# A change to a kernel

A Trainium2 kernel in Tile for eight cores. Each change is traced through the code before it is run; then its result is given, and at the end why.

## The inputs

From the reference program:

~~~python
D_MODEL = 1024
BATCH = 1
SEQ = 256
DEPTH = 2
CTX_LEN = 256
GRID_W = 64
N_HEADS = 8
QK_NOPE_DIM = 128
QK_ROPE_DIM = 64
V_HEAD_DIM = 128
Q_LORA_RANK = 256
KV_LORA_RANK = 256
ROPE_BASE = 10000.0
Q_BLOCK = 128
MLA_SCALE = (QK_NOPE_DIM + QK_ROPE_DIM) ** -0.5
MLA_WIDTH = N_HEADS * V_HEAD_DIM
S5_WIDTH = 1024
S5_GROUP = 16
S5_GROUPS = S5_WIDTH // S5_GROUP
S5_STATE = 64
DT_MIN = 1e-3
DT_MAX = 1e-1
D_FF = 2816
FFN_RESIDUAL_WEIGHT = 0.5
N_ADA = 9
EPS = 1e-6
IN_SPLITS = (Q_LORA_RANK, KV_LORA_RANK, QK_ROPE_DIM, S5_WIDTH, D_MODEL)
IN_COLS = Q_LORA_RANK + KV_LORA_RANK + QK_ROPE_DIM + S5_WIDTH + 2 * D_MODEL
kernel_name = "hybrid_mla_s5_macaron_dit"
~~~

The reference program's inputs, by name, type and shape, before any split over the cores:

~~~text
x: bfloat16 [1, 256, 1024]
c: bfloat16 [1, 1024]
ctx: bfloat16 [1, 256, 1024]
c_ctx: bfloat16 [1024]
ada_w: bfloat16 [2, 1024, 9216]
ada_b: bfloat16 [2, 9216]
norm_pre: bfloat16 [2, 3, 1024]
norm_post: bfloat16 [2, 3, 1024]
ffn_w_gate: bfloat16 [2, 2, 1024, 2816]
ffn_w_up: bfloat16 [2, 2, 1024, 2816]
ffn_w_down: bfloat16 [2, 2, 2816, 1024]
w_in: bfloat16 [2, 1024, 3648]
q_norm: bfloat16 [2, 256]
w_uq: bfloat16 [2, 256, 1536]
kv_norm: bfloat16 [2, 256]
w_ukv: bfloat16 [2, 256, 2048]
w_o_mla: bfloat16 [2, 1024, 1024]
s5_a_re: bfloat16 [2, 2, 64, 64]
s5_a_im: bfloat16 [2, 2, 64, 64]
s5_log_dt: bfloat16 [2, 2, 64]
s5_b_re: bfloat16 [2, 2, 64, 64, 16]
s5_b_im: bfloat16 [2, 2, 64, 64, 16]
s5_c_re: bfloat16 [2, 2, 64, 16, 64]
s5_c_im: bfloat16 [2, 2, 64, 16, 64]
s5_d: bfloat16 [2, 1024]
glu_w: bfloat16 [2, 1024, 1024]
glu_b: bfloat16 [2, 1024]
w_o_s5: bfloat16 [2, 1024, 1024]
w_out: bfloat16 [2, 1024, 1024]
~~~

## The kernel

This version passes the check below. Parts that the changes do not touch are left out, as marked.

~~~python
import math
import ml_dtypes
import numpy as np
import concourse.bass as bass
import concourse.tile as tile
from concourse import mybir
BF = mybir.dt.bfloat16
F32 = mybir.dt.float32
F16 = mybir.dt.float16
I32 = mybir.dt.int32
AF = mybir.ActivationFunctionType
OP = mybir.AluOpType
AX = mybir.AxisListType
PSUM = bass.MemoryType.PSUM
GROUPS = [list(range(8))]
ALL = ("core_a", "core_b", "hbm")
P = 128
DEPTH = 2
# ... lines 19 to 22 left out
T = 32
N = 256
NCH = 32
# ... lines 26 to 47 left out
def _tables():
# ... lines 49 to 59 left out
    ident = np.eye(128)
# ... lines 61 to 69 left out
def kernel(tc: tile.TileContext, ins: dict, outs: list) -> None:
    nc = tc.nc
    out = outs[0]
    V, S, G, PE, SY = nc.vector, nc.scalar, nc.gpsimd, nc.tensor, nc.sync
# ... lines 74 to 77 left out
    with es:
        cp = es.enter_context(tc.tile_pool(name="cst", bufs=1))
        wp = es.enter_context(tc.tile_pool(name="wts", bufs=1))
        fp = es.enter_context(tc.tile_pool(name="ffw", bufs=2))
        xp = es.enter_context(tc.tile_pool(name="xch", bufs=1))
        ap_ = es.enter_context(tc.tile_pool(name="act", bufs=1))
        s5p = es.enter_context(tc.tile_pool(name="s5w", bufs=1))
        pp = es.enter_context(tc.tile_pool(name="ps", bufs=6, space=PSUM))
        ps_ = es.enter_context(tc.tile_pool(name="pst", bufs=2, space=PSUM))
# ... lines 87 to 91 left out
        def sm_ps(name):
            return ps_.tile([P, 512], F32, name=name, tag="sm")
        cbf_h = const("cbf", np.concatenate([ident_np, np.ones((128, 128)), _eps_rows(bf)], 1).astype(bf))
        pid = SY.partition_id()
# ... lines 96 to 115 stand in the diff
        LDEP = mybir.DependencyInfo(mybir.DependencyClass.Sync, mybir.DependencyReason.DATA)
        def push(key, dst, src, us):
            LQ.append((key, dst, src, us))
        def pop(after=None):
            key, dst, src, us = LQ.pop(0)
            if dst is None:
                src()
                return 0.0
            ins_ = SY.dma_start(out=dst, in_=src)
            if after is not None:
                tc.add_manual_dep(ins_.ins, after.ins.name, LDEP, reason="load behind a send")
            return us
        def release(quota, after):
            while LQ and quota > 0.3:
                quota -= pop(after)
        def need(key):
            while any(e[0] == key for e in LQ):
                pop()
        adapair = wp.tile([P, 8, 1024], BF, name="adapair", tag="wout")
# ... lines 135 to 160 left out
        def load_mixer(l):
# ... lines 162 to 168 left out
            for i, base in enumerate((576, 1600, 2624)):
                for h in range(2):
                    push(key, w["ugg"][:, i, 4 * h:4 * h + 4], win[:, 4 * h:4 * h + 4, bass.ds(pid * 128 + base, 128)], 0.75)
            w["uq"] = wp.tile([P, 2, 256], BF, name="wuq", tag="wuq")
            push(key, w["uq"][:, :, 0:192], ins["w_uq"][l].rearrange("(k p) c -> p k c", p=P), 0.3)
            w["ukv"] = wp.tile([P, 2, 256], BF, name="wukv", tag="wukv")
            push(key, w["ukv"][:], ins["w_ukv"][l].rearrange("(k p) c -> p k c", p=P), 0.4)
            wk = wp.tile([P, 8, 256], BF, name="wk", tag="wk")
            src = w["lat"][:, :, 512:576]
            def derive():
                V.tensor_copy(wk[:, :, 0:128].rearrange("p k (h c) -> p k h c", h=2), src.unsqueeze(2).to_broadcast([P, 8, 2, 64]))
                sv = src.rearrange("p k (a b c) -> p k a b c", a=2, b=2)
                for h in range(2):
                    dv = wk[:, :, 128 + 64 * h:192 + 64 * h].rearrange("p k (a b c) -> p k a b c", a=2, b=2)
                    for b in range(2):
                        V.tensor_copy(dv[:, :, :, b], sv[:, :, :, 1 - b])
            def derive_q():
                sv = w["uq"][:, :, 128:192].rearrange("p k (a b c) -> p k a b c", a=2, b=2)
                dv = w["uq"][:, :, 192:256].rearrange("p k (a b c) -> p k a b c", a=2, b=2)
                for b in range(2):
                    V.tensor_copy(dv[:, :, :, b], sv[:, :, :, 1 - b])
# ... lines 190 to 207 stand in the diff
        ffw = {}
        ffw[0, 0] = load_ffn(0, 0)
        pop()
        pop()
        SY.dma_start(out=rowsA[48:120, :], in_=adb[0])
        SY.dma_start(out=rowsA[0:48, :], in_=ins["norm_pre"].rearrange("l s (k p) -> (l s k) p", p=P))
        need(("ffn", 0, 0))
        SY.dma_start(out=rowsD[0:16, :], in_=ins["s5_a_re"].rearrange("l d (q g) n -> (l d q) (g n)", g=2))
        SY.dma_start(out=rowsD[16:32, :], in_=ins["s5_a_im"].rearrange("l d (q g) n -> (l d q) (g n)", g=2))
        SY.dma_start(out=ldt[:], in_=ins["s5_log_dt"].rearrange("l d (q g) -> (l d q) g", g=2))
        SY.dma_start(out=rowsD[32:34, :], in_=ins["glu_b"][:])
        SY.dma_start(out=rowsD[34:36, :], in_=ins["s5_d"][:])
        def turned(src, n, name):
            t = cp.tile([P, n], F32, name=name)
            ps = ps_.tile([P, P], BF, name="tps", tag="sm")
            PE.transpose(ps[:, 0:n], src, ident[0:n, 0:n])
# ... lines 224 to 226 left out
        for s in ("c", "x"):
            X[s] = ap_.tile([P, 8, T], F32, name=f"X{s}", tag=f"X{s}", bufs=2)
# ... lines 229 to 233 left out
        def exchange(dst, src, stream, quota=1.6, **pat):
            with tc.collective(replica_groups=GROUPS, shared_outs=[dst], sems=1, stream=stream) as cc:
                (recv,) = cc.sems
                n = cc.remote_dma_broadcast_einops(dst, src, remote_sem=recv, **pat)
                trig = cc.last_trigger
                cc.wait_inc(recv, n, acquire=[dst])
# ... lines 240 to 243 left out
        def mod_send(l, sub):
            need(("ada", l, sub))
            w = adaw[l, sub]
            mps = sm_ps("mps")
            mv = mps[:, 0:6].rearrange("p (i v) -> p i v", v=2)
            for i in range(3):
                for k in range(8):
                    PE.matmul(mv[:, i], w[:, k, 128 * i:128 * i + 128], silc[:, k], start=(k == 0), stop=(k == 7))
            msend = ap_.tile([P, 3, 2], F32, name="msend", tag="msend")
            V.tensor_scalar(msend[:], mv, 0.5, None, OP.mult)
            mrecv = cp.tile([P, 24, 2], F32, name=f"mrecv{l}{sub}")
            exchange(mrecv[:].rearrange("p (r i) v -> p r (i v)", r=8), msend[:].rearrange("p i v -> p (i v)"), "mod", 0,
                     repeat="R p f -> S p R f")
            return mrecv
        def mod_use(l, sub, mrecv, which=("c", "x")):
            bias = adab[l][:, 24 * sub:24 * sub + 24]
            mt = mrecv[:].rearrange("p (m k) v -> p m k v", m=3)
            for s in which:
                if l == 1 and s == "c" and sub == 2:
                    continue
                vi = ("x", "c").index(s)
                md = cp.tile([P, 24], F32, name=f"M{l}{s}{sub}")
                V.tensor_tensor(md[:], mrecv[:, :, vi], bias, OP.add)
                A = cp.tile([P, 8], F32, name=f"A{l}{s}{sub}")
                V.scalar_tensor_tensor(A[:], md[:, 8:16], 1.0, npre8[:, l, sub], OP.add, OP.mult)
                mods[l, s, sub] = [A, md[:, 0:8], md[:, 16:24], None]
# ... lines 270 to 308 left out
        def enter(l, s, sub):
            A, B = mods[l, s, sub][0:2]
# ... lines 311 to 317 left out
            V.tensor_tensor(h[:], xa[:], bk(B), OP.add)
            H[s] = h
            HR[s] = gather_h(h, s)
        def tail(l, s, sub, make, e, nxt):
# ... lines 322 to 330 left out
            xn = ap_.tile([P, 8, T], F32, name=f"X{s}", tag=f"X{s}", bufs=2)
            V.tensor_tensor(xn[:], X[s][:], yg[:], OP.add)
            X[s] = xn
            if nxt is not None:
                yield from enter(nxt[0], s, nxt[1])
# ... lines 336 to 348 stand in the diff
            h = xp.tile([P, 8, T], F16, name="hs", tag="hs" + s)
            V.tensor_tensor(h[:], X[s][:], bt(rt[:]), OP.mult)
            HR[s] = gather_h(h, s)
        def modulate(s):
# ... lines 353 to 359 stand in the diff
            wg, wu, wd = ffw[l, f]
            act = ap_.tile([P, 3, N], BF, name="act", tag="act" + s)
            for m in range(3):
                mw = 128 if m < 2 else 96
                gu = mm_ps("gu")
                for i, wt in enumerate((wg, wu)):
                    for k in range(8):
                        mi = PE.matmul(gu[0:mw, 256 * i:256 * i + 256], wt[:, k, 128 * m:128 * m + mw], hr[:, :, k, :],
                                  start=(k == 0), stop=(k == 7))
                    if i == 0:
                        sg = ap_.tile([P, N], BF, name="sg", tag="sg", bufs=2)
                        S.activation(sg[0:mw], gu[0:mw, 0:256], AF.Silu)
                        fill(0.9)
# ... lines 373 to 375 left out
                fill(0.9)
                yield
            need(("ffd", l, f))
            snd = xp.tile([P, 8, 8, T], BF, name="snd", tag="snd" + s)
            for m2 in range(4):
                dps = mm_ps("dps")
                for j in range(2):
                    dm = 2 * m2 + j
                    for k in range(3):
                        kw = 128 if k < 2 else 96
                        PE.matmul(dps[:, 256 * j:256 * j + 256], wd[0:kw, k, 128 * dm:128 * dm + 128], act[0:kw, k],
                                  start=(k == 0), stop=(k == 2))
                dst = snd[:, :, 2 * m2:2 * m2 + 2, :].rearrange("p s m t -> p m s t")
                src = dps[:].rearrange("p (m s t) -> p m s t", m=2, s=8)
                if m2 < 3:
                    (V.tensor_copy if m2 == 1 else S.copy)(dst, src)
                    fill(0.5)
                    yield
                else:
                    V.tensor_copy(dst[:, 0], src[:, 0])
                    S.copy(dst[:, 1], src[:, 1])
# ... lines 397 to 399 left out
        def summed(s):
            def make():
                yps = sm_ps("yps")
                for r in range(8):
# ... lines 404 to 420 stand in the diff
        def s5_load(l):
            b = s5p.tile([P, 2, 8, 16], BF, name="s5b", tag=f"s5b{l}")
            c = s5p.tile([P, 2, 2, 64], BF, name="s5c", tag=f"s5c{l}")
            for i, nm in enumerate(("re", "im")):
# ... lines 425 to 436 stand in the diff
            ki = s5p.tile([P, 512], I32, name="ki", tag="s5q4")
            kf = s5p.tile([P, 512], F32, name="kf", tag="s5q5")
            a2 = s5p.tile([P, 512], F32, name="ang2", tag="s5q3")
            c = 0.25 + w / 1900
            V.tensor_scalar(ki[:, 0:w], ang, 1.0 / (2 * math.pi), None, OP.mult)
# ... lines 442 to 444 left out
            V.scalar_tensor_tensor(ang, kf[:, 0:w], -2 * math.pi, ang, OP.mult, OP.add)
# ... lines 446 to 449 left out
            V.tensor_scalar(a2[:, 0:w], ang, 1.5707, -2 * math.pi, OP.is_gt, OP.mult)
            yield c
            V.scalar_tensor_tensor(a2[:, 0:w], ang, math.pi / 2, a2[:, 0:w], OP.add, OP.add)
            S.activation(dst_c, a2[:, 0:w], AF.Sin)
            yield 2 * c
        f72 = lambda t: t.rearrange("p a b -> p (a b)")
# ... lines 456 to 461 stand in the diff
        ldtT = s5p.tile([P, 16], F32, name="ldtT")
        def s5_first():
            late["D"] = turned(rowsD[:], 36, "colD")
            are, aim = late["D"][:, 0:16], late["D"][:, 16:32]
            ldt2 = s5p.tile([16, 2, 64], BF, name="ldt2", tag="s5q3")
            V.tensor_copy(ldt2[:], ldt[:].unsqueeze(2).to_broadcast([16, 2, 64]))
            tps3 = ps_.tile([P, 16], BF, name="tps3", tag="sm")
            PE.transpose(tps3[:], ldt2[:].rearrange("p g n -> p (g n)"), ident[0:16, 0:16])
            V.tensor_copy(ldtT[:], tps3[:])
            dt, r, th, t1 = [sm[:, i] for i in range(4)]
# ... lines 472 to 474 left out
            rt = s5p.tile([P, 9, 16], F32, name="s5rt", tag="s5q3")
            tb = taus[:, 0:9].unsqueeze(2).to_broadcast([P, 9, 16])
            V.tensor_tensor(rt[:], r.unsqueeze(1).to_broadcast([P, 9, 16]), tb, OP.mult)
# ... lines 478 to 483 stand in the diff
            yield from sincos(f72(pw[:, 1]), f72(pw[:, 0]), f72(at[:]), 144)
            V.tensor_scalar(t2, t1, -1.0, 1.0, OP.mult, OP.add)
            V.reciprocal(t3, t2)
            V.scalar_tensor_tensor(em1, t1, 2.0, t3, OP.mult, OP.mult)
            V.tensor_scalar(er, em1, 1.0, None, OP.add)
            yield 0.9
            S.activation(s2, at[:, 1], AF.Sin, scale=0.5)
            V.tensor_tensor(t2, are, are, OP.mult)
            V.tensor_tensor(t3, aim, aim, OP.mult)
            V.tensor_tensor(t2, t2, t3, OP.add)
            V.reciprocal(den, t2)
            yield 0.9
            V.tensor_tensor(t1, s2, s2, OP.mult)
            V.scalar_tensor_tensor(t1, t1, -2.0, er, OP.mult, OP.mult)
            V.tensor_tensor(nr, t1, em1, OP.add)
            V.tensor_tensor(ni, er, pw[:, 1, 1], OP.mult)
            yield 0.9
            V.tensor_tensor(t1, nr, are, OP.mult)
            V.tensor_tensor(t2, ni, aim, OP.mult)
            V.tensor_tensor(t1, t1, t2, OP.add)
            V.tensor_tensor(fr, t1, den, OP.mult)
            yield 0.9
            V.tensor_tensor(t1, ni, are, OP.mult)
            V.tensor_tensor(t2, nr, aim, OP.mult)
            V.tensor_tensor(t1, t1, t2, OP.subtract)
            V.tensor_tensor(fi, t1, den, OP.mult)
# ... lines 510 to 516 stand in the diff
                br, bi = [s5raw[l][0][:, i].rearrange("p a c -> p c a") for i in range(2)]
                frb = fr[:, 8 * l:8 * l + 8].unsqueeze(1).to_broadcast([P, 16, 8])
                fib = fi[:, 8 * l:8 * l + 8].unsqueeze(1).to_broadcast([P, 16, 8])
                o = slice(8 * l, 8 * l + 8)
                V.tensor_tensor(bt1[:], br, frb, OP.mult)
                V.tensor_tensor(bt2[:], bi, fib, OP.mult)
                V.tensor_tensor(Bd[:, 0, :, o], bt1[:], bt2[:], OP.subtract)
                yield 0.6
                V.tensor_tensor(bt1[:], br, fib, OP.mult)
# ... lines 526 to 537 stand in the diff
            yield 0.6
            rot = s5p.tile([P, 2, 8, 64], BF, name="s5rot", tag="s5rot")
            yield from sincos(f72(rot[:, 1]), f72(rot[:, 0]), f72(ph[:]), 512)
            rho = s5p.tile([P, 8, 32], F32, name="s5rho", tag="s5rho")
            V.tensor_copy(rho[:], mag[:, 8, 8 * l:8 * l + 8].unsqueeze(2).to_broadcast([P, 8, 32]))
# ... lines 543 to 609 stand in the diff
                        if h == 0:
                            S.copy(K0[o, d, o], kv[o, 0, o])
                            S.copy(Kb[o, d, 1:4, o], kv[o, 1:4, o])
                        else:
                            S.copy(Kb[o, d, 4:8, o], kv[o, :, o])
# ... lines 615 to 622 stand in the diff
        qrow = cp.tile([P, 1], F32, name="qrow")
        qtab_h = const("qtab", qt_np.astype(bf))
        ktab_h = const("ktab", np.stack([kc_np, ks_np], 1).astype(bf))
        qtab = cp.tile([P, N], BF, name="qtab")
        ktab = cp.tile([P, 2, T], BF, name="ktab")
        def late_consts():
            SY.dma_start(out=qmask[:], in_=qm_h[:])
            SY.dma_start(out=qrow[:], in_=qrow_h[:])
            SY.dma_start(out=qtab[:], in_=qtab_h[:])
            SY.dma_start(out=ktab[:], in_=ktab_h[:][:, :, bass.ds(pid * T, T)])
        def mixer(l):
# ... lines 634 to 641 left out
            u = ap_.tile([P, 2, N], BF, name="u", tag="u", bufs=1)
# ... lines 643 to 685 left out
            def inputs(s):
                si = segs.index(s)
                ups = mm_ps("ups")
                for k in range(8):
                    PE.matmul(ups[:, 0:N], w["ugg"][:, 0, k], hr[s][:, :, k, :], start=(k == 0), stop=(k == 7))
                S.copy(u[:, si], ups[:, 0:N])
                for q in range(4):
                    V.tensor_scalar(um[:, q, si], u[:, si], qmask[:, q:q + 1], None, OP.mult)
            def gates(s):
                gps = mm_ps("gps")
                for i in range(2):
                    for k in range(8):
                        mi = PE.matmul(gps[:, N * i:N * i + N], w["ugg"][:, 1 + i, k], hr[s][:, :, k, :], start=(k == 0), stop=(k == 7))
                release(1.2, mi)
                gt = ap_.tile([P, 2, N], BF, name="gt", tag="gt" + s, bufs=1)
                S.activation(gt[:].rearrange("p a n -> p (a n)"), gps[:], AF.Tanh, scale=0.5)
                gate[s] = gt
# ... lines 703 to 709 stand in the diff
                Win = s5w[l]["Win"]
                if i == 0:
                    st["b"] = mm_ps("bri")
                    st["bs"] = s5p.tile([P, 2, 8, NCH], BF, name="bs", tag="s5q3")
                si = segs.index(s)
                for d in range(2):
                    for q in range(4):
                        c0 = 256 * i + NCH * (4 * d + q)
                        for j in range(8):
                            uv = um[:, q, si].rearrange("p (k j) -> p k j", j=8)[:, :, j]
                            if d == 1:
                                uv = uv[:, ::-1]
                            mi = PE.matmul(st["b"][:, c0:c0 + NCH], Win[:, d, i, j], uv, start=(j == 0), stop=(j == 7))
# ... lines 723 to 728 stand in the diff
                kk = cols(s)
                r12 = s5p.tile([P, 2, 8, NCH], BF, name="r12", tag="s5q4")
                r34 = s5p.tile([P, 2, 8, NCH], BF, name="r34", tag="s5q5")
                cs = rot[:, :, :, kk]
                b4 = [P, 2, 8, NCH]
                V.tensor_tensor(r12[:], bs[:, 0].unsqueeze(1).to_broadcast(b4), cs, OP.mult)
# ... lines 735 to 741 stand in the diff
                V.tensor_tensor(x2[:], r34[:, 1], r12[:, 1], OP.subtract)
                yield
                if s == "x":
                    for i, xx in enumerate((x1, x2)):
                        cr = ap_.tile([P, 8], F32, name="carry", tag=f"carry{i}")
                        V.tensor_tensor(cr[:], rho[:, :, 1], z[:, 0, i, :, NCH - 1], OP.mult)
                        yield
                        V.tensor_tensor(xx[:, :, 0], xx[:, :, 0], cr[:], OP.add)
# ... lines 750 to 752 left out
                for i, xx in enumerate((x1, x2)):
                    V.tensor_tensor_scan(fl(z[:, si, i]), fl(rho[:]), fl(xx[:]), 0.0, OP.mult, OP.add)
                    yield
                j0 = NCH - 1 if last and s == "c" else 0
                n = NCH - j0 if s == "c" else NCH - 1
                k0 = kk.start + j0
                cs = rot[:, :, :, k0:k0 + n]
                b4 = [P, 2, 8, n]
                p12, p34 = r12[:, :, :, 0:n], r34[:, :, :, 0:n]
                V.tensor_tensor(p12, z[:, si, 0, :, j0:j0 + n].unsqueeze(1).to_broadcast(b4), cs, OP.mult)
                yield
                V.tensor_tensor(p34, z[:, si, 1, :, j0:j0 + n].unsqueeze(1).to_broadcast(b4), cs[:, ::-1], OP.mult)
                yield
                V.tensor_tensor(so[:, 0, :, k0 + 1:k0 + 1 + n], p12[:, 0], p34[:, 0], OP.subtract)
                yield
# ... lines 768 to 774 stand in the diff
                uv = u[:, si].rearrange("p (k j) -> p k j", j=8)
                PE.matmul(yps[:, 0:N], Kb[:, 0, 0], u[:, si], start=True, stop=False, **mmk)
                for d in range(2):
                    for tau in range(1, 8):
                        if d == 0:
                            PE.matmul(yv[:, :, tau:8], Kb[:, 0, tau], uv[:, :, 0:8 - tau], start=False, stop=False, **mmk)
                        else:
                            mi = PE.matmul(yv[:, :, 0:8 - tau], Kb[:, 1, tau], uv[:, :, tau:8], start=False, stop=False, **mmk)
# ... lines 783 to 789 stand in the diff
                    for i in range(2):
                        for d in range(2):
                            sv = so[:, i, 4 * d + q, cols(s)]
                            if d == 1:
                                sv = sv[:, ::-1]
# ... lines 795 to 801 stand in the diff
                g1 = ap_.tile([P, N], F32, name="g1", tag="g1")
                S.activation(g1[:], yv1, AF.Square)
                V.tensor_scalar(g1[:], g1[:], 0.044715, 1.0, OP.mult, OP.add)
                V.tensor_tensor(g1[:], g1[:], yv1, OP.mult)
                S.activation(g1[:], g1[:], AF.Tanh, scale=0.7978845608028654)
                zt = xp.tile([P, N], BF, name="zt", tag="zt" + s)
                V.scalar_tensor_tensor(zt[:], g1[:], 1.0, yv1, OP.add, OP.mult)
# ... lines 809 to 812 left out
            def keys(s):
                si = segs.index(s)
                kps = mm_ps("knp")
                for k in range(2):
                    PE.matmul(kps[:, 0:N], w["ukv"][:, k, 0:128], lat[s][:, 2 + k], start=(k == 0), stop=(k == 1))
                for c2 in range(2):
                    for k in range(2):
                        PE.matmul(kps[:, N + 128 * c2:N + 128 * c2 + 128], lat[s][:, 2 + k, 128 * c2:128 * c2 + 128], w["ukv"][:, k, 128:256],
# ... lines 821 to 823 left out
            def queries(s):
                if "dq" not in st:
                    w["derive_q"]()
                    st["dq"] = True
                qps = mm_ps("qps")
                for i in range(2):
                    for k in range(2):
                        PE.matmul(qps[:, N * i:N * i + N], w["uq"][:, k, 128 * i:128 * i + 128], lat[s][:, k], start=(k == 0), stop=(k == 1))
                qn = ap_.tile([P, 2, N], F16, name="qn", tag="qn", bufs=1)
                S.copy(qn[:, 0], qps[:, 0:N])
                if s == "x":
                    V.tensor_tensor(qn[:, 1], qps[:, N:2 * N], qtab[:], OP.mult)
                else:
                    V.tensor_scalar(qn[:, 1], qps[:, N:2 * N], qrow[:, 0:1], None, OP.mult)
                kq[s] = qn
# ... lines 839 to 858 left out
            def attend(s):
                nk = 2 if s == "c" else 4
                pT = ap_.tile([P, 4, N], BF, name="pT", tag="pT", bufs=1)
                for qc, (pe, dg) in enumerate(att[s]):
# ... lines 863 to 865 left out
                    dst = pT[:, 0:nk, 128 * qc:128 * qc + 128]
                    src = tp[:, 0:128 * nk].rearrange("p (c q) -> p c q", c=nk)
# ... lines 868 to 883 left out
            def glu(s):
# ... lines 885 to 897 left out
            def mla_out(s):
                yp = mm_ps("yp")
                for r in range(8):
                    PE.matmul(yp[:, 0:N], w["omla"][:, r], orc[s][:, r], start=(r == 0), stop=(r == 7))
                ya = ap_.tile([P, N], F32, name="ya", tag="ya" + s)
                V.scalar_tensor_tensor(ya[:], gate[s][:, 0], 1.0, yp[:, 0:N], OP.add, OP.mult)
                st["ya", s] = ya
            def s5_out(s):
                yp = mm_ps("yp2")
                for r in range(8):
                    PE.matmul(yp[:, 0:N], w["os5"][:, r], zzr[s][:, r], start=(r == 0), stop=(r == 7))
                yb = ap_.tile([P, N], F32, name="yb", tag="g1")
                V.scalar_tensor_tensor(yb[:], gate[s][:, 1], 1.0, yp[:, 0:N], OP.add, OP.mult)
                ysn = xp.tile([P, 8, T], BF, name="ysn", tag="ysn" + s)
                V.scalar_tensor_tensor(ysn[:].rearrange("p s t -> p (s t)"), yb[:], 0.25, st["ya", s][:], OP.mult, OP.add)
                yr = xp.tile([P, 8, T], BF, name="yr", tag="yr" + s)
                exchange(yr[:], ysn[:], "s" + s, rearrange="R p S t -> S p R t")
# ... lines 915 to 920 stand in the diff
                            PE.matmul(wps[:, T * mo:T * mo + T], w["out"][:, r, 128 * mo:128 * mo + 128], yrc[s][:, r], start=(r == 0), stop=(r == 7))
                    return wps[:, 0:256]
                return make
# ... lines 924 to 929 left out
        def weave(pattern, **gens):
            for ch in pattern:
                next(gens[ch], None)
            run(*gens.values())
        ENG = mybir.EngineType
        with tc.manual_schedule(engines={ENG.PE, ENG.Activation, ENG.DVE}):
            colC = turned(rowsC[:], 16, "colC")
            silt = cp.tile([P, 16], F32, name="silt")
            S.activation(silt[:], colC[:], AF.Tanh, scale=0.5)
            silc = cp.tile([P, 8, 2], BF, name="silc")
# ... lines 940 to 942 left out
            for k in range(8):
                PE.transpose(xps[:, k], xin[:, 128 * k:128 * k + 128], ident[0:64, 0:64])
# ... lines 945 to 947 left out
            mr00 = mod_send(0, 0)
# ... lines 949 to 953 left out
            need(("ffd", 0, 0))
            SY.dma_start(out=rowsB[0:72, :], in_=adb[1])
            SY.dma_start(out=rowsB[72:120, :], in_=ins["norm_post"].rearrange("l s (k p) -> (l s k) p", p=P))
            SY.dma_start(out=rowsB[120:124, :], in_=ins["q_norm"].rearrange("l (i p) -> (l i) p", p=P))
            SY.dma_start(out=rowsB[124:128, :], in_=ins["kv_norm"].rearrange("l (i p) -> (l i) p", p=P))
            s5raw = {l: s5_load(l) for l in range(DEPTH)}
            adaw[0, 1] = load_ada(0, 1)
            need(("ada", 0, 1))
            late_consts()
# ... lines 963 to 970 stand in the diff
            colB = turned(rowsB[:], P, "colB")
            adab[1] = colB[:, 0:72]
# ... lines 973 to 976 left out
            next(kx)
            mr01 = mod_send(0, 1)
            next(kx)
            next(kx)
            tc_ = tail(0, "c", 0, summed("c"), 0, (0, 1))
            next(tc_)
            next(kx)
            mod_use(0, 1, mr01)
            next(tc_)
            next(kx)
            next(kx)
            next(kx)
            next(tc_, None)
# ... lines 990 to 997 stand in the diff
            m.inputs("c")
            tx = tail(0, "x", 0, summed("x"), 0, (0, 1))
            next(tx)
            m.states("c", 0)
            next(tx)
            m.states("c", 1)
# ... lines 1004 to 1016 stand in the diff
            m.attend("c")
            sx = m.scan("x")
# ... lines 1019 to 1022 left out
            m.queries("x")
            m.intra("x")
            m.glu("c")
# ... lines 1026 to 1029 left out
            m.s5_out("c")
# ... lines 1031 to 1033 left out
            next(tc_)
            m.glu("x")
            next(tc_)
            m.mla_out("x")
            run(tc_)
# ... lines 1039 to 1045 stand in the diff
            next(kc)
# ... lines 1047 to 1053 stand in the diff
            weave("kkktktkkktkk", k=core(1, 0, "c"), t=tail(0, "x", 2, summed("x"), 0, (1, 0)))
            mod_use(1, 1, mr11)
            weave("kkktktkkktkk", k=core(1, 0, "x"), t=tail(1, "c", 0, summed("c"), 0, (1, 1)))
            mr12 = mod_send(1, 2)
            mod_use(1, 2, mr12, ("x",))
# ... lines 1059 to 1063 left out
            next(tx)
            m.states("c", 0)
            next(tx)
# ... lines 1067 to 1096 left out
        of = xp.tile([P, 8, 256], BF, name="of", tag="hrc")
# ... lines 1098 to 1100 left out
~~~

## The check

Each version is built for the chip and then run in the instruction-level simulator with its race detector on. The run must end, and the outputs must be finite and agree with the reference within bounds. A version can fail by a data race, a semaphore race, a deadlock, NaN or inf, wrong values, a read of memory that it has not written, or a refusal by the build. The simulator fills memory that was never written with NaN and refuses most reads of bytes that still belong to an earlier tile. Tile gives a tile its slot at its first write; tiles of one tag take their slots in the order in which the code first writes them, while other ready work may be reordered; a deadlock over slots is found when the kernel is built.

## Change 1, to the kernel above

~~~diff
--- before.py
+++ after.py
@@ -96,20 +96,28 @@
         warm = cp.tile([P, 1], F32, name="warm")
         V.memset(warm[:], 0.0)
         S.activation(warm[:], warm[:], AF.Tanh)
+        CA = s5p.tile([P, 2, 9, 2, 16, 8], BF, name="s5CA")
+        PT = s5p.tile([P, 8, 2, 16, 8], BF, name="s5PT")
+        Bm = s5p.tile([P, 2, 8, 2, 16], BF, name="s5Bm")
+        Kb = s5p.tile([P, 2, 8, P], BF, name="s5Kb")
+        G.memset(CA[:], 0.0)
+        V.memset(PT[:], 0.0)
+        V.memset(Bm[:], 0.0)
+        V.memset(Kb[:], 0.0)
         rowsA = cp.tile([P, P], BF, name="rowsA")
         rowsB = cp.tile([P, P], BF, name="rowsB")
         rowsC = cp.tile([16, P], BF, name="rowsC")
         rowsD = cp.tile([36, P], BF, name="rowsD")
         V.memset(rowsA[:], 0.0)
+        cbf = cp.tile([P, 352], BF, name="cbf")
+        S.dma_start(out=cbf[:], in_=cbf_h[:])
         S.dma_start(out=rowsC[0:8, :], in_=ins["c"].rearrange("o (k p) -> (o k) p", p=P))
         S.dma_start(out=rowsC[8:16, :], in_=ins["c_ctx"].rearrange("(k p) -> k p", p=P))
-        cbf = cp.tile([P, 352], BF, name="cbf")
-        S.dma_start(out=cbf[:], in_=cbf_h[:])
         ident, ones = cbf[:, 0:128], cbf[:, 128:256]
         epst = cbf[:, 256:352].rearrange("p (e t) -> p e t", e=3)
         xin = xp.tile([2 * T, 1024], BF, name="xin", tag="os")
-        S.dma_start(out=xin[0:T, :], in_=ins["ctx"][0])
-        S.dma_start(out=xin[T:2 * T, :], in_=ins["x"][0])
+        SY.dma_start(out=xin[0:T, :], in_=ins["ctx"][0])
+        SY.dma_start(out=xin[T:2 * T, :], in_=ins["x"][0])
         adb = ins["ada_b"].rearrange("l (i p) -> l i p", p=P)
         ldt = cp.tile([16, 2], BF, name="ldt")
         LQ = []
@@ -190,18 +198,19 @@
             w["derive"], w["derive_q"] = derive, derive_q
             w["wk"] = wk
             return w
-        def load_mixer2(l):
+        def load_mixer2(l, part):
             w = mixw[l]
-            key2 = ("mix2", l)
-            for nm, src_ in (("omla", "w_o_mla"), ("glu", "glu_w"), ("os5", "w_o_s5")):
-                w[nm] = wp.tile([P, 8, 128], BF, name="w" + nm, tag="w" + nm)
-                v = ins[src_][l].rearrange("(k p) c -> p k c", p=P)
-                for h in range(2):
-                    push(key2, w[nm][:, 4 * h:4 * h + 4], v[:, 4 * h:4 * h + 4], 0.75)
-            w["out"] = wp.tile([P, 8, 1024], BF, name="wout", tag="wout")
-            v = ins["w_out"][l].rearrange("(k p) c -> p k c", p=P)
-            for k in range(8):
-                push(key2, w["out"][:, k], v[:, k], 0.8)
+            if part == 0:
+                for nm, src_ in (("omla", "w_o_mla"), ("glu", "glu_w"), ("os5", "w_o_s5")):
+                    w[nm] = wp.tile([P, 8, 128], BF, name="w" + nm, tag="w" + nm)
+                    v = ins[src_][l].rearrange("(k p) c -> p k c", p=P)
+                    for h in range(2):
+                        push(("mix2", l), w[nm][:, 4 * h:4 * h + 4], v[:, 4 * h:4 * h + 4], 0.75)
+            else:
+                w["out"] = wp.tile([P, 8, 1024], BF, name="wout", tag="wout")
+                v = ins["w_out"][l].rearrange("(k p) c -> p k c", p=P)
+                for k in range(8):
+                    push(("out", l), w["out"][:, k], v[:, k], 0.8)
         adaw = {}
         adaw[0, 0] = load_ada(0, 0)
         need(("ada", 0, 0))
@@ -336,13 +345,14 @@
         FQ = []
         def fill(us):
             while FQ and us > 0:
-                c = next(FQ[0], None)
+                c = next(FQ[0][1], None)
                 if c is None:
                     FQ.pop(0)
                 else:
                     us -= c
-        def drain_fill():
-            fill(1e9)
+        def drain(name):
+            while any(e[0] == name for e in FQ):
+                fill(0.01)
         late = {}
         def start(s):
             rt = norm_in(s)
@@ -353,7 +363,10 @@
             A, B = mods[0, s, 0][0:2]
             for k in range(8):
                 hk = HR[s][:, :, k, :]
-                V.tensor_scalar(hk, hk, A[:, k:k + 1], B[:, k:k + 1], OP.mult, OP.add)
+                if k % 2 == 0:
+                    V.tensor_scalar(hk, hk, A[:, k:k + 1], B[:, k:k + 1], OP.mult, OP.add)
+                else:
+                    S.activation(hk, hk, AF.Identity, bias=B[:, k:k + 1], scale=A[:, k:k + 1])
         def core(l, f, s):
             need(("ffn", l, f))
             hr = HR[s]
@@ -404,17 +417,6 @@
                     PE.matmul(yps[:, 0:256], ident, RC[s][:, r], start=(r == 0), stop=(r == 7))
                 return yps[:, 0:256]
             return make
-        FQ = []
-        def fill(us):
-            while FQ and us > 0:
-                c = next(FQ[0], None)
-                if c is None:
-                    FQ.pop(0)
-                else:
-                    us -= c
-        def drain_fill():
-            fill(1e9)
-        late = {}
         mixw = {}
         s5w = {}
         E = V
@@ -425,12 +427,6 @@
                 SY.dma_start(out=b[:, i], in_=ins["s5_b_" + nm][l].rearrange("d (q g) n c -> (g n) (d q) c", g=2))
                 SY.dma_start(out=c[:, i], in_=ins["s5_c_" + nm][l].rearrange("d g c n -> (g c) d n"))
             return b, c
-        CA = s5p.tile([P, 2, 2, 9, 4, 2, 16], BF, name="s5CA")
-        Bm = s5p.tile([P, 2, 2, 4, 2, 16], BF, name="s5Bm")
-        Kb = s5p.tile([P, 2, 8, P], BF, name="s5Kb")
-        G.memset(CA[:], 0.0)
-        G.memset(Bm[:], 0.0)
-        G.memset(Kb[:], 0.0)
         taus = s5p.tile([P, 64], F32, name="taus")
         G.iota(taus[:], pattern=[[1, 64]], base=0, channel_multiplier=0, allow_small_or_imprecise_dtypes=True)
         def sincos(dst_s, dst_c, ang, w):
@@ -456,6 +452,7 @@
         sm = s5p.tile([P, 16, 16], F32, name="s5sm")
         pw = s5p.tile([P, 2, 9, 16], F32, name="s5pw")
         pwb = s5p.tile([P, 2, 9, 16], BF, name="s5pwb")
+        pwr = s5p.tile([P, 2, 8, 2, 2, 4], BF, name="s5pwr")
         mag = s5p.tile([P, 9, 16], F32, name="s5mag")
         at = s5p.tile([P, 9, 16], F32, name="s5at")
         Bd = s5p.tile([P, 2, 16, 16], BF, name="s5B")
@@ -478,6 +475,7 @@
             V.tensor_tensor(at[:], th.unsqueeze(1).to_broadcast([P, 9, 16]), tb, OP.mult)
             S.activation(mag[:], rt[:], AF.Exp)
             S.activation(t1, r, AF.Tanh, scale=0.5)
+            S.activation(warm[:], warm[:], AF.Silu)
         def s5_early():
             are, aim = late["D"][:, 0:16], late["D"][:, 16:32]
             (dt, r, th, t1, t2, t3, em1, er, s2, nr, ni, den, fr, fi) = [sm[:, i] for i in range(14)]
@@ -510,7 +508,11 @@
             yield 0.9
             V.tensor_tensor(pwb[:, 0], pw[:, 0], mag[:], OP.mult)
             V.tensor_tensor(pwb[:, 1], pw[:, 1], mag[:], OP.mult)
-            yield 0.4
+            for d in range(2):
+                src = pwb[:, :, 0:8].rearrange("p i t (l d q) -> p i t l d q", l=2, d=2)[:, :, :, :, d]
+                for i in range(2):
+                    V.tensor_copy(pwr[:, i, :, :, d], src[:, i, ::-1] if d == 0 else src[:, i])
+            yield 1.0
             bt1 = s5p.tile([P, 16, 8], F32, name="s5bt1", tag="s5q4")
             bt2 = s5p.tile([P, 16, 8], F32, name="s5bt2", tag="s5q5")
             for l in range(DEPTH):
@@ -526,12 +528,35 @@
                 V.tensor_tensor(bt2[:], bi, frb, OP.mult)
                 V.tensor_tensor(Bd[:, 1, :, o], bt1[:], bt2[:], OP.add)
                 yield 0.6
-        def s5_params(l):
-            c = s5raw[l][1]
+        def s5_in(l):
             w = s5w[l] = {}
-            Win = s5p.tile([P, 2, 2, 8, P], BF, name="s5Win", tag="s5Win")
-            PT = s5p.tile([P, 2, 8, 4, 2, 16], BF, name="s5PT", tag="s5PT")
-            G.memset(PT[:], 0.0)
+            Win = w["Win"] = s5p.tile([P, 2, 2, 8, P], BF, name="s5Win", tag="s5Win")
+            lo = slice(8 * l, 8 * l + 8)
+            b4 = [P, 4, 16, 8]
+            for i in range(2):
+                for jh in range(2):
+                    js = slice(4 * jh, 4 * jh + 4)
+                    pr, pi = [pwr[:, a, js, l].rearrange("p t d q -> p t (d q)").unsqueeze(2).to_broadcast(b4) for a in range(2)]
+                    bR, bI = [Bd[:, a, :, lo].unsqueeze(1).to_broadcast(b4) for a in range(2)]
+                    e1 = s5p.tile([P, 5, 16, 8], BF, name="s5e1", tag="s5e1")
+                    e2 = s5p.tile([P, 5, 16, 8], BF, name="s5e2", tag="s5e2")
+                    V.tensor_tensor(e1[:, 0:4], pr, bR if i == 0 else bI, OP.mult)
+                    V.tensor_tensor(e2[:, 0:4], pi, bI if i == 0 else bR, OP.mult)
+                    yield 0.7
+                    for h in range(2):
+                        o = slice(64 * h, 64 * h + 64)
+                        V.tensor_tensor(PT[o, js, h], e1[o, 0:4], e2[o, 0:4], OP.subtract if i == 0 else OP.add)
+                    yield 9.0
+                    for d in range(2):
+                        wps = ps_.tile([P, 4, P], F32, name="wps", tag="sm")
+                        for j4 in range(4):
+                            for q in range(4):
+                                PE.matmul(wps[32 * q:32 * q + 32, j4], PT[:, 4 * jh + j4, :, :, 4 * d + q].rearrange("p g c -> p (g c)"),
+                                          ident, start=True, stop=True, tile_position=(0, 32 * q), skip_group_check=True)
+                        (V.tensor_copy if d else S.copy)(Win[:, d, i, js], wps[:])
+                    yield 0.5
+        def s5_rot(l):
+            w = s5w[l]
             ph = s5p.tile([P, 8, 64], F32, name="s5ph", tag="s5ph")
             V.tensor_tensor(ph[:], at[:, 8, 8 * l:8 * l + 8].unsqueeze(2).to_broadcast([P, 8, 64]),
                             taus[:].unsqueeze(1).to_broadcast([P, 8, 64]), OP.mult)
@@ -543,67 +568,51 @@
             V.memset(rho[:, :, 0:1], 0.0)
             w["rot"], w["rho"] = rot, rho
             yield 0.4
+        def s5_out(l):
+            c = s5raw[l][1]
+            lo = slice(8 * l, 8 * l + 8)
             cdup = s5p.tile([P, 2, 2, 2, 64], BF, name="s5cd", tag="s5q4")
             V.tensor_copy(cdup[:], c[:].unsqueeze(3).to_broadcast([P, 2, 2, 2, 64]))
-            CT = s5p.tile([P, 2, 2, 16, 4], BF, name="s5CT", tag="s5CT")
-            for d in range(2):
-                for i in range(2):
-                    cps = ps_.tile([P, P], BF, name="cps", tag="sm")
-                    PE.transpose(cps[:], cdup[:, i, d].rearrange("p u n -> p (u n)"), ident)
-                    cv = cps[:].rearrange("p (q g c) -> p q g c", q=4, g=2)
-                    S.copy(CT[0:64, i, d].rearrange("p c q -> p q c"), cv[0:64, :, 0])
-                    S.copy(CT[64:128, i, d].rearrange("p c q -> p q c"), cv[64:128, :, 1])
-                yield 0.3
-            def scatter(dst, src, scale):
+            for h in range(2):
+                o = slice(64 * h, 64 * h + 64)
+                V.tensor_copy(Bm[o, :, :, h], Bd[o, :, :, lo].rearrange("p i c a -> p i a c"))
+            CT = s5p.tile([P, 2, 16, 8], BF, name="s5CT", tag="s5CT")
+            yield 9.0
+            cps = ps_.tile([P, 2, 2, P], BF, name="cps", tag="sm")
+            for i in range(2):
+                for d in range(2):
+                    PE.transpose(cps[:, i, d], cdup[:, i, d].rearrange("p u n -> p (u n)"), ident)
+            for i in range(2):
+                cv = cps[:, i].rearrange("p d (q g c) -> p (d q) g c", q=4, g=2)
                 for h in range(2):
                     o = slice(64 * h, 64 * h + 64)
-                    S.activation(dst[o, :, :, h], src[o].rearrange("p t c q -> p t q c"), AF.Copy, scale=scale)
-            for d in range(2):
-                lo = 8 * l + 4 * d
-                pr = pwb[:, 0, :, lo:lo + 4].unsqueeze(2).to_broadcast([P, 9, 16, 4])
-                pi = pwb[:, 1, :, lo:lo + 4].unsqueeze(2).to_broadcast([P, 9, 16, 4])
-                cr = CT[:, 0, d].unsqueeze(1).to_broadcast([P, 9, 16, 4])
-                ci = CT[:, 1, d].unsqueeze(1).to_broadcast([P, 9, 16, 4])
-                bR, bI = Bd[:, 0, :, lo:lo + 4], Bd[:, 1, :, lo:lo + 4]
-                for h in range(2):
-                    S.copy(Bm[64 * h:64 * h + 64, d, 0, :, h], bR[64 * h:64 * h + 64].rearrange("p c q -> p q c"))
-                    S.copy(Bm[64 * h:64 * h + 64, d, 1, :, h], bI[64 * h:64 * h + 64].rearrange("p c q -> p q c"))
-                prj, pij = pwb[:, 0, 0:8, lo:lo + 4], pwb[:, 1, 0:8, lo:lo + 4]
-                if d == 0:
-                    prj, pij = prj[:, ::-1], pij[:, ::-1]
-                prj = prj.unsqueeze(2).to_broadcast([P, 8, 16, 4])
-                pij = pij.unsqueeze(2).to_broadcast([P, 8, 16, 4])
-                bRb = bR.unsqueeze(1).to_broadcast([P, 8, 16, 4])
-                bIb = bI.unsqueeze(1).to_broadcast([P, 8, 16, 4])
-                for n, dst, x0, y0, x1, y1, op, sc in (
-                        (9, CA[:, d, 0], pr, cr, pi, ci, OP.subtract, 1.0),
-                        (9, CA[:, d, 1], pr, ci, pi, cr, OP.add, -1.0),
-                        (8, PT[:, 0], prj, bRb, pij, bIb, OP.subtract, 1.0),
-                        (8, PT[:, 1], prj, bIb, pij, bRb, OP.add, 1.0)):
-                    e1 = s5p.tile([P, 9, 16, 4], BF, name="s5e1", tag="s5e1", bufs=2)
-                    e2 = s5p.tile([P, 9, 16, 4], BF, name="s5e2", tag="s5e2")
-                    V.tensor_tensor(e1[:, 0:n], x0, y0, OP.mult)
-                    yield 0.4
-                    V.tensor_tensor(e2[:, 0:n], x1, y1, OP.mult)
-                    yield 0.5
-                    V.tensor_tensor(e1[:, 0:n], e1[:, 0:n], e2[:, 0:n], op)
-                    scatter(dst, e1[:, 0:n], sc)
-                    yield 0.4
-                for i in range(2):
-                    for jh in range(2):
-                        wps = ps_.tile([P, 4, P], BF, name="wps", tag="sm")
-                        for j4 in range(4):
-                            PE.transpose(wps[:, j4], PT[:, i, 4 * jh + j4].rearrange("p q g c -> p (q g c)"), ident)
-                        V.tensor_copy(Win[:, d, i, 4 * jh:4 * jh + 4], wps[:])
-                        yield 0.4
-            K0 = s5p.tile([P, 2, P], BF, name="s5K0", tag="s5e1", bufs=2)
+                    S.activation(CT[o, i].rearrange("p c a -> p a c"), cv[o, :, h], AF.Copy, scale=1.0 - 2.0 * i)
+            yield 0.3
+            for i in range(2):
+                for t0, n in ((0, 4), (4, 5)):
+                    ts = slice(t0, t0 + n)
+                    b4 = [P, n, 16, 8]
+                    pr, pi = [pwb[:, a, ts, lo].unsqueeze(2).to_broadcast(b4) for a in range(2)]
+                    cr, ci = [CT[:, a].unsqueeze(1).to_broadcast(b4) for a in range(2)]
+                    e1 = s5p.tile([P, 5, 16, 8], BF, name="s5e1", tag="s5e1")
+                    e2 = s5p.tile([P, 5, 16, 8], BF, name="s5e2", tag="s5e2")
+                    V.tensor_tensor(e1[:, 0:n], pr, cr if i == 0 else ci, OP.mult)
+                    V.tensor_tensor(e2[:, 0:n], pi, ci if i == 0 else cr, OP.mult)
+                    yield 0.8
+                    for h in range(2):
+                        o = slice(64 * h, 64 * h + 64)
+                        V.tensor_tensor(CA[o, i, ts, h], e1[o, 0:n], e2[o, 0:n], OP.add if i == 0 else OP.subtract)
+                    yield 0.8
+            yield 9.0
+            K0 = s5p.tile([P, 2, P], BF, name="s5K0", tag="s5K0")
             V.memset(K0[:], 0.0)
             for d in range(2):
+                dq = slice(4 * d, 4 * d + 4)
                 for h in range(2):
                     kps = sm_ps("kps")
                     for i in range(2):
-                        PE.matmul(kps[:], Bm[:, d, i].rearrange("p q g c -> p (q g c)"),
-                                  CA[:, d, i, 4 * h:4 * h + 4].rearrange("p a q g c -> p (a q g c)"), start=(i == 0), stop=(i == 1))
+                        PE.matmul(kps[:], Bm[:, i, dq].rearrange("p q g c -> p (q g c)"),
+                                  CA[:, i, 4 * h:4 * h + 4, :, :, dq].rearrange("p a g c q -> p a q (g c)"), start=(i == 0), stop=(i == 1))
                     kv = kps[:].rearrange("p (a m) -> p a m", a=4)
                     for q in range(4):
                         o = slice(32 * q, 32 * q + 32)
@@ -615,8 +624,9 @@
                     yield 0.2
             V.tensor_tensor(K0[:, 0], K0[:, 0], K0[:, 1], OP.add)
             V.scalar_tensor_tensor(Kb[:, 0, 0], ident, late["D"][:, 34 + l:35 + l], K0[:, 0], OP.mult, OP.add)
-            w["CA"], w["Win"], w["Kb"] = CA, Win, Kb
             yield 0.4
+        def s5_all(l):
+            return [(("in", l), s5_in(l)), (("rot", l), s5_rot(l)), (("out", l), s5_out(l))]
         qmask = cp.tile([P, 4], F32, name="qmask")
         qm_h = const("qm", (np.arange(128)[:, None] // 32 == np.arange(4)[None, :]).astype(np.float32))
         qrow_h = const("qrow", (np.arange(128)[:, None] < 64).astype(np.float32))
@@ -703,7 +713,7 @@
             cols = lambda s: slice(NCH * segs.index(s), NCH * segs.index(s) + NCH)
             def states(s, i):
                 if "b" not in st:
-                    drain_fill()
+                    drain(("in", l))
                     st["z"] = s5p.tile([P, 2, 2, 8, NCH], BF, name="z12", tag="s5ph")
                     st["so"] = s5p.tile([P, 2, 8, 64], BF, name="so", tag="so")
                     G.memset(st["so"][:, :, :, 0:1], 0.0)
@@ -723,6 +733,7 @@
                 release(1.2, mi)
                 S.copy(st["bs"][:, i].rearrange("p a k -> p (a k)"), st["b"][:, 256 * i:256 * i + 256])
             def scan(s):
+                drain(("rot", l))
                 sw = s5w[l]
                 rot, rho = sw["rot"], sw["rho"]
                 z, so, bs = st["z"], st["so"], st["bs"]
@@ -735,7 +746,7 @@
                 yield
                 V.tensor_tensor(r34[:], bs[:, 1].unsqueeze(1).to_broadcast(b4), cs[:, ::-1], OP.mult)
                 yield
-                x1 = s5p.tile([P, 8, NCH], F32, name="x1", tag="s5e1", bufs=2)
+                x1 = s5p.tile([P, 8, NCH], F32, name="x1", tag="s5e1")
                 x2 = s5p.tile([P, 8, NCH], F32, name="x2", tag="s5e2")
                 V.tensor_tensor(x1[:], r12[:, 0], r34[:, 0], OP.add)
                 yield
@@ -768,7 +779,7 @@
                 V.tensor_tensor(so[:, 1, :, k0 + 1:k0 + 1 + n], p12[:, 1], p34[:, 1], OP.add)
             mmk = dict(skip_group_check=True)
             def intra(s):
-                Kb = s5w[l]["Kb"]
+                drain(("out", l))
                 si = segs.index(s)
                 yps = mm_ps("s5y")
                 yv = yps[:, 0:N].rearrange("p (k j) -> p k j", j=8)
@@ -783,7 +794,6 @@
                 release(1.2, mi)
                 st["yps", s] = yps
             def readout(s):
-                CA = s5w[l]["CA"]
                 so, yps = st["so"], st["yps", s]
                 yv = yps[:, 0:N].rearrange("p (k j) -> p k j", j=8)
                 for q in range(4):
@@ -795,7 +805,7 @@
                             for t in range(8):
                                 tau = t + 1 if d == 0 else 8 - t
                                 PE.matmul(yv[32 * q:32 * q + 32, :, t],
-                                          CA[:, d, i, tau, q].rearrange("p g c -> p (g c)"), sv, start=False,
+                                          CA[:, i, tau, :, :, 4 * d + q].rearrange("p g c -> p (g c)"), sv, start=False,
                                           stop=(d == 1 and i == 1 and t == 7), tile_position=(0, 32 * q), **mmk)
             def gelu(s):
                 yv1 = st["yps", s][:, 0:N]
@@ -915,6 +925,7 @@
                 yrc[s] = yr
             def mixed(s):
                 def make():
+                    need(("out", l))
                     wps = sm_ps("wops")
                     for mo in range(8):
                         for r in range(8):
@@ -963,8 +974,8 @@
             mixw[0] = load_mixer(0)
             release(3.6, None)
             adaw[0, 2] = load_ada(0, 2)
-            FQ += [s5_early(), s5_params(0)]
-            fill(2.0)
+            FQ += [("early", s5_early())] + s5_all(0)
+            fill(1.0)
             mod_use(0, 0, mr00)
             modulate("c")
             run(core(0, 0, "c"))
@@ -990,8 +1001,7 @@
             m = mixer(0)
             run(tc_, kx)
             m.latents("c")
-            mr02 = mod_send(0, 2)
-            load_mixer2(0)
+            load_mixer2(0, 0)
             ffw[0, 1] = load_ffn(0, 1)
             adaw[1, 0] = load_ada(1, 0)
             fill(3.0)
@@ -1004,13 +1014,15 @@
             m.keys("c")
             weave("ssxssssssss", s=m.scan("c"), x=tx)
             m.gates("c")
+            mr02 = mod_send(0, 2)
+            load_mixer2(0, 1)
+            m.queries("c")
             m.intra("c")
-            m.queries("c")
-            mod_use(0, 2, mr02)
             m.latents("x")
             m.scores("c")
             m.readout("c")
             m.gelu("c")
+            mod_use(0, 2, mr02)
             m.inputs("x")
             m.states("x", 0)
             m.states("x", 1)
@@ -1039,7 +1051,7 @@
             mr10 = mod_send(1, 0)
             adaw[1, 1] = load_ada(1, 1)
             ffw[1, 0] = load_ffn(1, 0)
-            FQ.append(s5_params(1))
+            FQ += s5_all(1)
             kc = core(0, 1, "c")
             m.s5_out("x")
             next(kc)
@@ -1047,7 +1059,8 @@
             weave("tktktkkkkkk", k=kc, t=tail(0, "x", 1, m.mixed("x"), 1, (0, 2)))
             mod_use(1, 0, mr10)
             mixw[1] = load_mixer(1)
-            load_mixer2(1)
+            load_mixer2(1, 0)
+            load_mixer2(1, 1)
             weave("kkktktkkktkk", k=core(0, 1, "x"), t=tail(0, "c", 2, summed("c"), 0, (1, 0)))
             mr11 = mod_send(1, 1)
             adaw[1, 2] = load_ada(1, 2)
~~~

### Trace

1. Hunks in order.
   - 96: CA, PT and Bm are reshaped and, with Kb, zeroed at the top; cbf loads before rowsC; xin moves to the SY queue.
   - 190: `load_mixer2(l, part)`; w_out now has key `("out", l)`.
   - 336/404: FQ holds (name, generator) pairs; `drain(name)` replaces `drain_fill`; a duplicate FQ block is removed.
   - 353: odd k of `modulate` goes to ScalarE.
   - 425/456/478: old tiles removed, `pwr` added, a Silu warms the table.
   - 510-615: `s5_params` splits into `s5_in`, `s5_rot`, `s5_out`. Tags are s5e1, s5e2, s5Win, s5ph, s5rot, s5rho, s5q3/4/5, s5CT, s5K0, PSUM "sm".
   - 703-795: `states` drains "in", `scan` drains "rot", `intra` drains "out"; x1 loses `bufs=2`.
   - 915: `need(("out", l))`.
   - 963-1059: FQ filled by `s5_all`; mod_send(0,2) and w_out later; `m.queries("c")` before `m.intra("c")`.

2. Space in s5p. CA is 2·9·2·16·8·2 = 9216 bytes, as before; PT 4096 and Bm 1024 likewise. pwr adds 512 and K0 512; e1 goes from 2·1152 to 1280, and e2 from 1152 to 1280. The net is +128 bytes, so no sum is formed.

3. Operands. `PT[:, 4 * jh + j4, :, :, 4 * d + q]` has g stride 128 and c stride 8 over 16 values, so (g c) is one run of 32 at stride 8. The output partitions 32q match tile_position (0, 32q), as the Trainium skill's tensor-engine page asks of column tiles. `wps` of [P,4,128] F32 is 2 KiB, one bank. The readout slice of CA has the same strides. CA, PT and Bm are zeroed in full before the half writes, and both halves h cover their own g. `S.activation(hk, hk, AF.Identity, bias=..., scale=...)` takes [P,1] operands, which ScalarE accepts. These close.

4. `late`, `FQ` and `fill` remain defined at the earlier place. The mixer's own `s5_out(s)` is local, so `s5_all` keeps the outer one.

5. w_out shares tag "wout" with adapair. Part 1 is pushed after `mr02 = mod_send(0, 2)`, and `need(("out", l))` guards the read. What `load_ada` puts in adapair is left out; the order of mod_send and w_out is the old one.

6. Now the drains. `fill(0.01)` loops `while FQ and us > 0`. When a generator returns None it is popped, us is untouched, and the loop takes one step of the next generator. So popping "in" always runs the first step of "rot", and popping "rot" always runs the first step of "out".

7. How far is FQ by `m.states("c", 0)` of layer 0? Visible budget: fill(1.0); core(0,0,"c") with six fill(0.9) and three fill(0.5); the same for kx; fill(3.0). That makes 20 calls.
   - `s5_early` costs sincos(144), 0.9·4, 1.0, and 0.6·2 per layer: near 8.5, so roughly the first 9 calls.
   - `s5_in` has four rounds of 0.7, 9.0, 0.5. A fill(0.9) takes 0.7 then 9.0 and stops; the next takes 0.5 then 0.7 and stops. That is two calls or more a round, about 8 calls.
   - Two or three calls remain for `s5_rot`, with sincos at c = 0.25 + 512/1900 = 0.52 a unit, and for `s5_out`, which needs a dozen. `s5_out` cannot be finished; `s5_rot` most likely is not. Fills in left-out lines would have to add about 14 calls to change this.

8. Question: do the unfinished generators share slots with the mixer? Pool s5p has bufs=1.
   - bs: `name="bs", tag="s5q3"`, first written by the `S.copy` in `states`, read by `scan`'s r12 and r34 multiplies.
   - a2: `name="ang2", tag="s5q3"`, written inside sincos.
   - r12: `tag="s5q4"`; cdup: `name="s5cd", tag="s5q4"`.
   - x1, x2: tags s5e1, s5e2, with one slot each, shared with e1, e2.
   In the passing code `drain_fill()` in `states` finished all of these first. Now it does not.

9. Case A: sincos of rot not finished at `states`. `drain(("in", 0))` leaves rot at an early yield and bs takes s5q3. Then `scan("c")` opens with `drain(("rot", l))`, which emits `V.tensor_scalar(a2[:, 0:w], ...)` for s5q3. That write waits for the release of bs, whose last readers are the r12 and r34 multiplies, emitted later on VectorE. `manual_schedule` names DVE, and its queue is FIFO, so the a2 write waits for instructions behind it. If a2 was already written before bs, the `S.copy` into bs waits for a2's release, whose last reader `S.activation(dst_c, a2...)` is behind it on ScalarE. Either way there is a cycle.

10. Case B: rot's sincos finished before `states`. By step 6 the pop of rot also runs the first step of out: `V.tensor_copy(cdup[:], ...)` takes s5q4, then `yield 9.0`. The readers of cdup are the `PE.transpose` into cps, in the second step. If that step is left to `drain(("out", l))` in `intra`, r12's write in `scan("c")` waits for those transposes. Does anything on PE before them need VectorE work after r12? Yes: `m.queries("c")` now precedes `m.intra("c")`; its `w["derive_q"]()` copies w["uq"] columns 192:256 on VectorE, behind r12, and its qps matmuls for i=1 read columns 128:256. PE waits for derive_q, derive_q for r12, and r12 for PE transposes behind those matmuls. A cycle again.

11. Case C: out past the transposes but suspended between the e1/e2 multiplies and the CA combine. x1 then waits for e1's release, whose reader follows x1 on VectorE. Also a cycle. The only free path is rot finished before `states` and out paused at a harmless yield or complete before `scan("c")`, which step 7's count does not reach.

12. Layer 1. `FQ += s5_all(1)` is followed by four cores, 36 calls, against about 25 needed, so its generators can end before use. That does not help layer 0.

13. Forecast: the split drains leave work of rot and out unfinished while `states` and `scan` claim s5q3, s5q4 and s5e1 with one slot each. The a2/bs cycle on s5q3 is met first, with cdup/r12 behind it. Slot waits form a cycle, found when the kernel is built. What remains uncertain is fill calls in left-out lines.

Verdict before the run: it deadlocks (chance of passing: 9 in 100).

### Result

The version deadlocked.

~~~text
concourse.bass_interp.DeadlockException: Deadlock detected!
Tile so_3596 (needed by I-3597, InstMemset from kernel.py::719) is waiting for a slot of tag 'so' (without tag= or offset=, a tile's tag is its name) of pool 's5w' (bufs=1); all of that tag's slots are held by so_1043.
Tile ang2_1009 (needed by I-1216, InstTensorScalarPtr from kernel.py::446) is waiting for a slot of tag 's5q3' of pool 's5w' (bufs=1); all of that tag's slots are held by bs_1046.
If the tiles on a line above must be live at the same time, raise bufs= for their tag or give some of them another tag.
Core 0, ins I-1217, InstTensorScalarPtr from kernel.py::448 deadlocked waiting for instruction I-1216, InstTensorScalarPtr from kernel.py::446 to complete in instruction I-1217
Core 0, ins I-1218, InstActivation from kernel.py::449 deadlocked waiting for instruction I-1217, InstTensorScalarPtr from kernel.py::448 to complete in instruction I-1218
Core 0, ins I-1220, InstTensorCopy from kernel.py::567 deadlocked waiting for instruction I-1217, InstTensorScalarPtr from kernel.py::448 to start in instruction I-1220
Core 0, ins I-1221, InstMemset from kernel.py::568 deadlocked waiting for instruction I-1220, InstTensorCopy from kernel.py::567 to complete in instruction I-1221
Core 0, ins I-1223, InstTensorCopy from kernel.py::575 deadlocked waiting for instruction I-1221, InstMemset from kernel.py::568 to start in instruction I-1223
Core 0, ins I-1224, InstTensorCopy from kernel.py::578 deadlocked waiting for instruction I-1223, InstTensorCopy from kernel.py::575 to start in instruction I-1224
Core 0, ins I-1225, InstTensorCopy from kernel.py::578 deadlocked waiting for instruction I-1224, InstTensorCopy from kernel.py::578 to start in instruction I-1225
Core 0, ins I-1229, InstTensorTensor from kernel.py::745 deadlocked waiting for instruction I-1218, InstActivation from kernel.py::449 to complete in instruction I-1229
[cut]
~~~

## Trying a fix

Step 9 found this: ang2_1009, needed by I-1216 at line 446, waits for s5q3, held by bs_1046; I-1229 at line 745 waits behind. The repair must finish rot before bs, and separate cdup/r12 and e1/x1 of steps 10 and 11. The message is cut.

~~~diff
--- before.py
+++ after.py
@@ -572,5 +572,5 @@
             c = s5raw[l][1]
             lo = slice(8 * l, 8 * l + 8)
-            cdup = s5p.tile([P, 2, 2, 2, 64], BF, name="s5cd", tag="s5q4")
+            cdup = s5p.tile([P, 2, 2, 2, 64], BF, name="s5cd", tag="s5e1")
             V.tensor_copy(cdup[:], c[:].unsqueeze(3).to_broadcast([P, 2, 2, 2, 64]))
             for h in range(2):
@@ -715,4 +715,5 @@
                 if "b" not in st:
                     drain(("in", l))
+                    drain(("rot", l))
                     st["z"] = s5p.tile([P, 2, 2, 8, NCH], BF, name="z12", tag="s5ph")
                     st["so"] = s5p.tile([P, 2, 8, 64], BF, name="so", tag="so")
@@ -747,6 +748,6 @@
                 V.tensor_tensor(r34[:], bs[:, 1].unsqueeze(1).to_broadcast(b4), cs[:, ::-1], OP.mult)
                 yield
-                x1 = s5p.tile([P, 8, NCH], F32, name="x1", tag="s5e1")
-                x2 = s5p.tile([P, 8, NCH], F32, name="x2", tag="s5e2")
+                xs = s5p.tile([P, 2, 8, NCH], F32, name="xs", tag="s5q3")
+                x1, x2 = xs[:, 0], xs[:, 1]
                 V.tensor_tensor(x1[:], r12[:, 0], r34[:, 0], OP.add)
                 yield
~~~

The angles finish before bs takes s5q3, and xs follows the two reads of bs. The remaining out work uses only s5e1 and s5e2 in s5p's shared slots, so it may stay split until intra. No slot grows: xs needs 2048 bytes, like ang2, and cdup 1024 of 1280. The risk is a left-out layer 1 order that writes the next bs before the scan ends, or a hidden second fault in the moved loads. Passing is more likely than not. Chance of passing: 72 in 100.

The patched version passed the check.

The run confirms that the three edits together build and pass in the simulator; the patched version was not run on a chip. The patch cures the fault: "rot" finishes before `bs` is written. It gives up leaving "rot" unfinished until `scan`, whose own drain now has nothing left to do. The moves of `cdup`, `x1` and `x2` were not tested alone. A separate tag for `bs` would also remove the reported wait on s5q3, at the cost of space, but it was not run.

## Why change 1 failed

The deciding rule is that a tile takes its slot at its first write, and that with bufs=1 the first write of the next tile of the tag waits until the last access to the tile before it, here a read, is done. That a tile takes its slot at its first write comes from the check's text, and the wait for a slot that is held from the message. Before the change `drain_fill()` ran in `states`, so every generator had ended before the mixer wrote a tile of a shared tag of pool s5p.

On a chip. The build stops while the instructions are being ordered, so no program exists and nothing reaches a chip.

The trace in hindsight. Step 9, first branch, decided it. The message adds a data edge to its queue argument: the read of `rot` waits for the Sin activation. Step 6 is borne out: popping rot ran the start of out, I-1223.

Step 7 is false at "0.9·4": `s5_early` shows five `yield 0.9`, so 4.5, and with sincos(144) at about 2.6 the sum is about 10.5, not 8.5. "needs a dozen" is also false: about 7 calls of 0.9 finish `s5_out`. The total of 20 visible calls stands. Step 7's "about 14 calls" and step 12's "about 25 needed" inherit that overcount.

Steps 7 and 12 rest on left-out fills; step 9's other branch did not occur. Steps 10 and 11 were not run separately. The patched version has neither of their faults: `cdup` shares s5e1 only with tiles of the generators, and `x1` and `x2` are views of `xs` on s5q3.

To carry over. When a change replaces one full drain of background generators with drains by name, list every tag that an unfinished generator shares with the foreground code and whose slots can all be held. Check both directions, a generator tile that follows a foreground tile and the reverse: the first write must not wait for a reader that itself waits for that write, through data or through the order of an engine's queue.
